# A change to a kernel

A Trainium2 kernel in Tile. Each change is traced through the code before it is run; then its result is given, and at the end why.

## The inputs

From the reference program:

~~~python
D_MODEL = 1024
BATCH = 1
SEQ = 4096
DEPTH = 1
HEAD_DIM = 64
MIX_WIDTH = D_MODEL
ATTN_WIDTH = MIX_WIDTH // 2
ATTN_Q_HEADS = ATTN_WIDTH // HEAD_DIM
ATTN_KV_HEADS = 2
KV_WIDTH = ATTN_KV_HEADS * HEAD_DIM
WINDOW = 128
ATTN_BLOCK = 128
RWKV_WIDTH = MIX_WIDTH // 4
RWKV_HEADS = RWKV_WIDTH // HEAD_DIM
DECAY_LORA = 64
ICLR_LORA = 64
RWKV_LN_EPS = 64e-5
GLA_VAL_WIDTH = MIX_WIDTH // 4
GLA_HEADS = 4
GLA_VAL_DIM = GLA_VAL_WIDTH // GLA_HEADS
GLA_KEY_WIDTH = GLA_VAL_WIDTH // 2
GLA_KEY_DIM = GLA_KEY_WIDTH // GLA_HEADS
GLA_GATE_LORA = 16
GLA_GATE_NORMALIZER = 16.0
GLA_CHUNK = 64
IN_SPLITS = (ATTN_WIDTH, KV_WIDTH, KV_WIDTH, ATTN_WIDTH,
             3 * RWKV_WIDTH, RWKV_WIDTH,
             GLA_KEY_WIDTH, GLA_KEY_WIDTH, GLA_VAL_WIDTH, GLA_VAL_WIDTH)
IN_WIDTH = 2 * ATTN_WIDTH + 2 * KV_WIDTH + 4 * RWKV_WIDTH + 2 * GLA_KEY_WIDTH + 2 * GLA_VAL_WIDTH
NORM_EPS = 1e-6
kernel_name = "hybrid_swa_rwkv7_gla_parallel_heads"
~~~

The reference program's inputs, by name, type and shape:

~~~text
x: float32 [1, 4096, 1024]
c: float32 [1, 1024]
ada_w: float32 [1, 1024, 3072]
ada_b: float32 [1, 3072]
norm_pre: float32 [1, 1024]
norm_post: float32 [1, 1024]
w_in: float32 [1, 1024, 3072]
w_out: float32 [1, 1024, 1024]
attn_sinks: float32 [1, 8]
rwkv_mu_rkv: float32 [1, 768]
rwkv_mu_w: float32 [1, 1024]
rwkv_mu_a: float32 [1, 1024]
rwkv_w0: float32 [1, 256]
rwkv_w1: float32 [1, 1024, 64]
rwkv_w2: float32 [1, 64, 256]
rwkv_a0: float32 [1, 256]
rwkv_a1: float32 [1, 1024, 64]
rwkv_a2: float32 [1, 64, 256]
rwkv_k_k: float32 [1, 256]
rwkv_k_a: float32 [1, 256]
rwkv_r_k: float32 [1, 4, 64]
rwkv_ln_w: float32 [1, 256]
rwkv_ln_b: float32 [1, 256]
gla_gk1: float32 [1, 1024, 16]
gla_gk2: float32 [1, 16, 128]
gla_gk_b: float32 [1, 128]
gla_norm_w: float32 [1, 64]
~~~

## The kernel

This version passes the check below. Parts that the changes do not touch are left out, as marked.

~~~python
import itertools
import math
from contextlib import ExitStack
import numpy as np
import concourse.bass as bass
import concourse.tile as tile
from concourse import mybir
from concourse._compat import with_exitstack
F16 = mybir.dt.float16
F32 = mybir.dt.float32
BF16 = mybir.dt.bfloat16
I32 = mybir.dt.int32
# ... lines 13 to 17 left out
P = 128
D = 1024
T = 4096
NT = 256
NS = T // NT
KD = D // P
HD = 64
EM05 = math.exp(-0.5)
LN2 = math.log(2.0)
GATE_LIMIT = 30.0
HOP, VL, AL, PL = 0.4, 0.2, 0.2, 0.06
EXP_TABLE, LN_TABLE = 1, 2
LIFT = {}
LAG = {"l": 150}
URGENT = 150
TILING_WAIT = 0.6
LANES = ((0.06, 1.04e-3, VL), (0.02, 1.0e-3, AL), (0.1, 2.3e-3, 0.0), (0.0, 1e-3 / 2.4, PL), (0.05, 0.0, 2.0))
SIZE = {F16: 2, BF16: 2, F32: 4, I32: 4}
ENGINES = ("PE", "DVE", "Activation", "Pool", "SP")
HOP_FROM = {"PE": 0.037, "DVE": 0.034, "Activation": 0.034, "Pool": 0.06, "SP": 0.6}
HOP_INTO = {"PE": 0.02, "Pool": 0.04, "SP": 0.03}
class Pool:
    def __init__(self, pool, bufs, held):
        self.pool, self.bufs, self.held = pool, bufs, held
    def tile(self, shape, dt, bufs=None, **kw):
        t = self.pool.tile(shape, dt, **kw) if bufs is None else self.pool.tile(shape, dt, bufs=bufs, **kw)
        self.held[t.tensor.name] = self.bufs if bufs is None else bufs
        return t
class Step:
    __slots__ = ("ins", "eng", "occ", "lat", "table", "array", "bytes", "half", "rank", "needs", "turn", "start", "end", "then", "joint")
class Order:
    def __init__(self, tc):
        self.tc, self.held, self.masks, self.lag, self.urgent, self.joint = tc, {}, {}, 0, 0, 0
        self.behind = None
        self.steps = []
        self.wrote, self.read, self.users, self.slots, self.known = {}, {}, {}, {}, set()
    def pool(self, pool, bufs=1):
        return Pool(pool, bufs, self.held)
    def region(self, ap):
# ... lines 57 to 63 left out
        row = math.prod(t.shape[1:]) * SIZE[t.dtype] // size
# ... lines 65 to 75 left out
    def note(self, eng, name, outs, ins, func, r):
        st = Step()
        st.ins, st.eng, st.table, st.array, st.bytes, st.then = r.ins, str(eng.engine).split(".")[-1], None, None, 0, []
        st.joint = self.joint
        st.half, st.rank = None, len(self.steps) + self.lag
        e, o = st.eng, outs[0]
        on_psum = [a for a in ins if str(a.tensor.space) == bass.MemoryType.PSUM]
        n = max(math.prod(a.shape[1:]) for a in [o, *ins[:1]])
        cols = len([a for a in ins[1:] if math.prod(a.shape[1:]) == 1]) if n > 1 else 0
        if e == "PE":
            f32, lhs = ins[0].dtype == F32, self.region(ins[0])
            n = math.prod(o.shape[1:])
            _, p0, p1, _ = self.region(o)
# ... lines 89 to 97 left out
        elif e == "SP":
            st.bytes = math.prod(ins[0].shape) * SIZE[ins[0].dtype]
            kb = st.bytes / 1024
            st.occ = 0.47
            st.lat = next((t for k, t in ((8, 1.9), (32, 2.0), (128, 2.3), (256, 2.6), (512, 3.5)) if kb <= k), 4.8)
# ... lines 103 to 119 left out
        else:
            if name == "tensor_reduce":
                n = math.prod(ins[0].shape[1:])
# ... lines 123 to 134 left out
        k, st.needs, st.turn = len(self.steps), {}, []
# ... lines 136 to 138 left out
        tiles = {a.tensor.name: a.tensor for a in [*outs, *ins]}
        if e == "SP" and self.behind is not None:
            st.turn.append(self.behind)
        def need(j, data=False):
            st.needs[j] = st.needs.get(j, False) or data
# ... lines 144 to 189 left out
        for k, st in enumerate(steps):
# ... lines 191 to 196 left out
        for k, st in enumerate(steps):
# ... lines 198 to 201 left out
        for k, st in enumerate(steps):
# ... lines 203 to 263 left out
        self.gate, self.at = None, 0
# ... lines 265 to 269 left out
        held = self.banks.setdefault(tag, [])
# ... lines 271 to 273 left out
class Lane:
    def __init__(self, model, eng, fixed, rate, late, serial=False):
        self.model, self.eng, self.fixed, self.rate, self.late, self.clock, self.table = model, eng, fixed, rate, late, 0.0, 0
        self.serial, self.busy = serial, []
    def __getattr__(self, name):
        f = getattr(self.eng, name)
        def call(*args, **kw):
# ... lines 281 to 285 left out
            outs = [aps[0].tensor.name] + ([kw["accum_out"].tensor.name] if kw.get("accum_out") is not None else [])
            accum = kw.get("accum_out")
            self.model.order.behind = self.model.gate if self.model.stage in ("c", "g") else None
            self.model.order.lag = LAG.get(self.model.stage, 0) - self.model.order.urgent
            self.model.order.note(self.eng, name, aps[:1] + ([] if accum is None else [accum]),
                                  [a for a in aps[1:] if a is not accum], next((a for a in args if isinstance(a, AF)), None), r)
            m, t = self.model, self.clock if self.serial else self.model.now
            for o in [a.tensor.name for a in aps[1:]] + outs:
                w, by = m.wrote.get(o, (0.0, self))
                t = t if by is self else max(t, w + HOP)
            for o in outs:
                t = max([t] + [v + HOP for by, v in m.read.get(o, {}).items() if by is not self])
            n = max(math.prod(a.shape[1:]) for a in aps[:2]) if name != "matmul" else math.prod(aps[0].shape[1:])
            if name in ("matmul", "transpose") and self.rate < 0.5e-3:
                n = math.prod(aps[0].shape[1:]) * (4 if aps[1].dtype == F32 else 1) * (1 if aps[0].shape[0] > 64 else 0.55)
# ... lines 301 to 309 left out
            else:
                at = 0
                for at, (a, b) in enumerate(self.busy):
# ... lines 313 to 319 left out
            end = t + took + self.late
            if name == "dma_start":
                size = math.prod(aps[0].shape) * SIZE[aps[0].dtype]
# ... lines 323 to 333 left out
for _n, _w in (("c", 8), ("bsh", 8), ("bsc", 8), ("npre", 8), ("muw", 8), ("mua", 8), ("mu", 6),
               ("a0", 2), ("kk", 2), ("ka", 2), ("rk", 2), ("lnw", 2), ("lnb", 2), ("gnw", 1)):
# ... lines 336 to 339 left out
def hybrid_kernel(ctx, tc, x, xc, rows, ada1, adaw, w1, wl, w2, wo, cst, abias, out):
    nc = tc.nc
    model = Model(tc)
    V = Lane(model, nc.vector, *LANES[0])
    S = Lane(model, nc.scalar, *LANES[1])
    G = Lane(model, nc.gpsimd, *LANES[2])
    PE = Lane(model, nc.tensor, *LANES[3], serial=True)
    SP = Lane(model, nc.sync, *LANES[4])
    def pool_of(at, name, bufs=1, **kw):
        return model.order.pool(at.enter_context(tc.tile_pool(name=name, bufs=bufs, **kw)), bufs)
    cp = pool_of(ctx, "const", 1)
    dp = pool_of(ctx, "dram", 1, space=DRAM)
    st = pool_of(ctx, "small", 3)
    first = cp.tile([P, 2 * P + NVC], F32, name="first")
    SP.dma_start(first, cst[:, 0 : 2 * P + NVC])
    ident, ones, vt = first[:, 0:P], first[:, P : 2 * P], first[:, 2 * P :]
    def vcol(name, j=None):
        a, b = VC[name]
        return vt[:, a:b] if j is None else vt[:, a + j : a + j + 1]
    expo = cp.tile([P, 8], F32, name="expo")
    V.memset(expo, -0.5)
    def rsqrt(y, v, n):
        G.tensor_tensor(y, v, expo[:, :n], op=ALU.pow)
    def pow2(sc, inv, ss):
        e = st.tile([P, 1], I32, tag="p2e", name="p2e")
        V.tensor_single_scalar(e, ss.bitcast(I32), 23, op=ALU.logical_shift_right)
        V.tensor_single_scalar(e, e, 1, op=ALU.add)
        V.tensor_single_scalar(e, e, 1, op=ALU.logical_shift_right)
        e2 = st.tile([P, 1], I32, tag="p2f", name="p2f")
        V.tensor_scalar(e2, e, -1, 204, op0=ALU.mult, op1=ALU.add)
        V.tensor_single_scalar(sc.bitcast(I32), e2, 23, op=ALU.logical_shift_left)
        V.tensor_single_scalar(e, e, 50, op=ALU.add)
        V.tensor_single_scalar(inv.bitcast(I32), e, 23, op=ALU.logical_shift_left)
    hscr = dp.tile([NS, P, 2 * KD * NT], F16, name="hscr")
    gscr = dp.tile([1, D], F32, name="gscr")
# ... lines 375 to 378 left out
    gs = cp.tile([P, KD], F32, name="gs")
    sh = cp.tile([P, KD], F32, name="sh")
    hscale = cp.tile([P, 1], F32, name="hscale")
    hinv = cp.tile([P, 1], F32, name="hinv")
    scol = cp.tile([P, KD], F32, name="scol")
    def load_w(hi, lo, inv, s32, src=None, gen=None, sp=None):
# ... lines 385 to 387 left out
            gen(s32)
        ss = st.tile([P, 1], F32, tag="wss", name="wss")
        S.activation(hi, s32, AF.Square, accum_out=ss)
        sp = mt("wssp") if sp is None else sp
        PE.matmul(sp[:, 0:1], ones, ss, start=True, stop=True)
        tot = st.tile([P, 1], F32, tag="wtot", name="wtot")
        V.tensor_copy(tot, sp[:, 0:1])
        sc = st.tile([P, 1], F32, tag="wsc", name="wsc")
        pow2(sc, inv, tot)
        S.activation(hi, s32, AF.Identity, scale=sc)
        V.scalar_tensor_tensor(lo, s32, sc, hi, op0=ALU.mult, op1=ALU.subtract)
    ps = pool_of(ctx, "ps", 1, space=PSUM)
    def pst(tag, name, bufs=1):
        bufs = 2 if tag == "pj" else bufs
        t = ps.tile([P, 512], F32, tag=tag, name=name, bufs=bufs)
        model.take(tag, bufs, t.tensor.name)
        return t
    def pjt(name):
        return pst("pj", name, 2)
    def mt(name):
        return pst("m", name)
    def mq(name):
        return pst("mq", name)
    wa = pool_of(ctx, "wa", 1)
    sp_ = pool_of(ctx, "shared", 1)
    def t_hT(name="hT"):
        return sp_.tile([P, 2, KD, NT], F16, tag="hT", name=name, bufs=2)
    def t_x(name="xt"):
        return sp_.tile([P, 2, D], F32, tag="xt", name=name, bufs=1)
    def t_A(shape, name, dt=F32):
        return sp_.tile(shape, dt, tag="AT", name=name, bufs=2)
    def wslot(name):
        return wa.tile([P, KD, 256], F16, tag="w", name=name, bufs=10)
    def run(steps):
        for _ in steps:
            pass
    def proj(po, W, c0, cw, hT):
        whi, wlo = W[0], W[1]
        n = 0
        for k in range(KD):
            for a, b in ((whi, 0), (whi, 1), (wlo, 0)):
                PE.matmul(po, a[:, k, c0 : c0 + cw], hT[:, b, k, :], start=(n == 0), stop=(n == 3 * KD - 1))
                n += 1
            yield
    def proj_tok(po, W, c0, cw, hT, t0):
        whi, wlo = W[0], W[1]
        n = 0
        for k in range(KD):
            for a, b in ((whi, 0), (wlo, 0), (whi, 1)):
                PE.matmul(po, hT[:, b, k, t0 : t0 + P], a[:, k, c0 : c0 + cw], start=(n == 0), stop=(n == 3 * KD - 1))
                n += 1
            yield
    E = [dict() for _ in range(NS)]
    burst = itertools.count(1)
    def joint(on=True):
        model.order.joint = next(burst) if on else 0
    live = []
    done = set()
    def streams(*lst):
        for rank, name, gen, i in lst:
            live.append([rank, i if i is not None else 0, name, gen(i), (), 0.0, ()])
    def emit():
        while live:
# ... lines 451 to 463 left out
            model.lift, model.stage, model.at = LIFT.get(best[2], 0), best[2], best[1]
            need = next(best[3], done)
# ... lines 466 to 476 left out
    S.activation(th, vcol("c"), AF.Tanh, scale=0.5)
    V.scalar_tensor_tensor(scol, th, 1.0, vcol("c"), op0=ALU.add, op1=ALU.mult)
    V.tensor_single_scalar(scol, scol, 0.5, op=ALU.mult)
    def gla_values(hT, W, vg, a, pv):
        if W["gv"][0].shape[-1] == 272:
            yield from proj_tok(pv[:, :272], W["gv"], 0, 272, hT, a * P)
        else:
            yield from proj_tok(pv[:, :256], W["gv"], 0, 256, hT, a * P)
            yield from proj_tok(pv[:, 256:272], W["gk1"], 0, 16, hT, a * P)
        S.activation(vg[:, a, 0:256], pv[:, :256], AF.Identity, scale=W["gv"][2])
        S.activation(vg[:, a, 256:272], pv[:, 256:272], AF.Identity, scale=W["gk1"][2])
    def gla_gate(vg, zlT, ga, gl, tile_of):
        zp = tile_of("zp")
        for a in range(2):
            PE.transpose(zp[:17, a * P : (a + 1) * P], vg[:, a, 256:273], ident)
# ... lines 492 to 499 left out
        S.activation(ga, ga, AF.Exp, scale=-1.0)
        S.activation(ga, ga, AF.Ln, bias=1.0)
        V.scalar_tensor_tensor(gl, gp[:, :NT], 0.0, ga, op0=ALU.min, op1=ALU.subtract)
    def gla_norm(osb, osq):
        S.activation(osq, osb, AF.Square)
# ... lines 505 to 508 left out
        rsqrt(orr, og, 8)
        o3 = osb.rearrange("p a (h n) -> p (a h) n", n=HD)
        V.tensor_tensor(o3, o3, orr.rearrange("p (g o) -> p g o", o=1).to_broadcast([P, 8, HD]), op=ALU.mult)
    def gla_mix(osb, dst, ot):
        for a in range(2):
            for b in range(2):
                PE.transpose(ot[:, b * NT + a * P : b * NT + (a + 1) * P], osb[:, a, b * P : (b + 1) * P], ident)
        S.activation(dst.rearrange("p b n -> p (b n)"), ot, AF.Identity, scale=vcol("gnw"))
    w_inv = [cp.tile([P, 1], F32, name=f"winv{n}") for n in range(8)]
    wo_ss = cp.tile([P, 2 * KD], F32, name="wo_ss")
    wo_sc = cp.tile([P, 1], F32, name="wo_sc")
    g_h = [cp.tile([P, 1], F32, name=f"gh{n}") for n in range(4)]
    lsc = cp.tile([P, 8], F32, name="lsc")
    fneg = cp.tile([P, 8], F32, name="fneg")
    fiv = cp.tile([P, 8], F32, name="fiv")
    k_sc = cp.tile([P, 2], F32, name="k_sc")
    kq_s = cp.tile([P, 1], F32, name="kq_s")
    kept = cp.tile([P, 392], F32, name="kept")
    bdm, gk2s, sinks = kept[:, 0:256], kept[0:17, 256:384], kept[:, 384:392]
    with ExitStack() as p1:
        soon = ("tables", "scolb", "uw", "w0p0", "w0p1", "one16", "mu_s", "mu_c", "a0h")
        late = ("td", "tf0", "tf1", "Sst0", "Sst1", "lnx")
        tags = ("gvh", "gvl", "xh", "b1", "gl", "bl", "cs", "ch", "gw", "zs", "gaw", "gacc", "zl0", "zl1", "zl2", "early",
                "zb1", "ta", "em", "ep", "zb0", "b2", "zb2", "kg", "kt", "egm", "egp", "qg", "vg", "c2", "middle",
                "AS", "osb", "c3", "KB", "ATm", "c1", "RA", "UV", "BK", "cd", "em0", "bon", "ysb", "rs", "Ss", "lasts")
        wk1 = {n: pool_of(p1, f"work1{n}", 1) for n in tags}
        class pp:
            @staticmethod
            def tile(shape, dt, name):
                return wk1["early" if name in soon else "lasts" if name in late else "middle"].tile(shape, dt, name=name)
        def wt(shape, name, bufs=1, dt=F32, tag=None):
            tag = tag or name
            return wk1[tag].tile(shape, dt, tag=tag, name=name, bufs=bufs)
        def b2(shape, name, dt=F32):
            return wt(shape, name, 3, dt, "b2")
        def b1(shape, name, dt=F32):
            return wt(shape, name, 3, dt, "b1")
        def cs2(shape, name, dt=F32):
            return wt(shape, name, 2, dt, "c2")
        def cs1(shape, name, dt=F32):
# ... lines 549 to 555 stand in the diff
            tag = tag or RING[next(stc)]
            if tag == "AT":
                if not atq:
                    t = t_A([P, 2, 1024], "stg")
                    atq.extend(t[:, a, :] for a in range(2))
                t = atq.pop(0)
            else:
                t = wt([P, 1024], "stg" + tag, 2 if tag in ("RA", "UV") else 1, tag=tag)
            return t
        tables = pp.tile([P, 771], F32, name="tables")
        masks = pp.tile([P, 3 * P + 32], F32, name="masks")
        w2s, a2s, w0s = tables[0:HD, 0:256], tables[:, 0:256], tables[0:HD, 256:512]
        CT, CTG = tables[:, 512:642], tables[:, 642:771]
# ... lines 569 to 574 left out
        def load_tokens(i, a):
            xh = wt([P, D], "xh", 1)
            SP.dma_start(xh, x[i * NT + a * P : i * NT + (a + 1) * P, :])
            E[i]["xh"] = xh
        def load_channels(i):
            xt = E[i]["xt"] = t_x().rearrange("p a d -> p (a d)").rearrange("p (k t) -> p k t", k=KD)
            SP.dma_start(xt, xc[i])
# ... lines 582 to 586 left out
        for name in ("gv", "gk1", "L", "k", "r", "v", "gqk"):
            inv = cp.tile([P, 1], F32, name="iv" + name)
            Wt[name] = (gvh, gvl, inv) if name in ("gv", "gk1") else (wslot(name + "h"), wslot(name + "l"), inv)
        def w_pieces(n):
            r = []
            for h in range(2):
                t = half_tile()
                SP.dma_start(t, w1[:, n * 2048 + h * 1024 : n * 2048 + (h + 1) * 1024])
                r.append((slice(4 * h, 4 * h + 4), t.rearrange("p (k c) -> p k c", k=4)))
            return r
        def split_w(name, pieces, cols=slice(0, 256), plain=False):
            hi, lo, inv = Wt[name][0][:, :, cols], Wt[name][1][:, :, cols], Wt[name][2]
            ss = st.tile([P, 2], F32, tag="wss2", name="wss2")
            m = len(pieces)
            for h, (ks, t) in enumerate(pieces):
                yield [t]
                S.activation(hi[:, ks], t, AF.Square, accum_out=ss[:, h : h + 1])
            yield [ss, "m"]
            sp = mt("wssp")
            PE.matmul(sp[:, 0:m], ones, ss[:, 0:m], start=True, stop=True)
            tot = st.tile([P, 1], F32, tag="wtot", name="wtot")
            V.tensor_reduce(tot, sp[:, 0:m], axis=AX.X, op=ALU.add)
            sc = st.tile([P, 1], F32, tag="wsc", name="wsc")
            pow2(sc, inv, tot)
            for ks, t in pieces:
                S.activation(hi[:, ks], t, AF.Identity, scale=sc)
                V.scalar_tensor_tensor(lo[:, ks], t, sc, hi[:, ks], op0=ALU.mult, op1=ALU.subtract)
            yield
        def finish_w(name):
            inv = Wt[name][2]
            V.tensor_scalar(inv, inv, hinv, None, op0=ALU.mult)
            if name in "rkv":
                n = "rkv".index(name)
                js = slice(2 * n, 2 * n + 2)
                V.tensor_scalar(mu_s[:, js], vcol("mu")[:, js], inv, None, op0=ALU.mult)
                V.tensor_scalar(mu_c[:, js], mu_c[:, js], inv, None, op0=ALU.mult)
            elif name == "gqk":
                V.tensor_single_scalar(gq_s, inv, 32.0 ** -0.5, op=ALU.mult)
            done.add(("W" + name, 0))
        gq_s = cp.tile([P, 1], F32, name="gq_s")
        mu_s = pp.tile([P, 6], F32, name="mu_s")
        mu_c = pp.tile([P, 6], F32, name="mu_c")
        V.tensor_scalar(mu_c, vcol("mu"), -1.0, 1.0, op0=ALU.mult, op1=ALU.add)
        x0 = t_x()
        for a in range(2):
            SP.dma_start(x0[:, a], x[a * P : (a + 1) * P, :])
        gvp = w_pieces(0)
        gks = wt([P, KD, 16], "gk1s", 1, tag="gl")
        SP.dma_start(gks, w1src(5))
        wlt = half_tile().rearrange("p (k c) -> p k c", k=KD)
        SP.dma_start(wlt, wl)
        def first_x():
            junk = wt([P, D], "xh", 1)
            ssx = st.tile([P, 2], F32, tag="ssx", name="ssx")
            for a in range(2):
                S.activation(junk, x0[:, a], AF.Square, accum_out=ssx[:, a : a + 1])
            msx = st.tile([P, 2], F32, tag="msx", name="msx")
            V.tensor_scalar(msx, ssx, 1.0 / D, 1e-6, op0=ALU.mult, op1=ALU.add)
            rsx = st.tile([P, 2], F32, tag="rsx", name="rsx")
            rsqrt(rsx, msx, 2)
            turned = []
            for a in range(2):
                V.tensor_scalar(x0[:, a], x0[:, a], rsx[:, a : a + 1], None, op0=ALU.mult)
            for n, tag in enumerate(("tr", "y", "sq", "pj")):
                tp = pst(tag, "tp").rearrange("p (a n) -> p a n", a=2)
                for kk in range(2):
                    k = 2 * n + kk
                    for a in range(2):
                        PE.transpose(tp[:, kk, a * P : (a + 1) * P], x0[:, a, k * P : (k + 1) * P], ident)
# ... lines 656 to 661 stand in the diff
            L32 = [(slice(4 * h, 4 * h + 4), half_tile(("BK", "UV")[h]).rearrange("p (k c) -> p k c", k=4)) for h in range(2)]
            for ks, t in L32:
                for k in range(4):
                    V.tensor_scalar(t[:, k, 128:192], wlt[:, ks.start + k, 0:64], vcol("muw", ks.start + k), None, op0=ALU.mult)
                    V.tensor_scalar(t[:, k, 192:256], wlt[:, ks.start + k, 64:128], vcol("mua", ks.start + k), None, op0=ALU.mult)
# ... lines 667 to 676 stand in the diff
                          start=k == 0, stop=k == KD - 1)
        run(early())
        load_constants()
        adr_s = cs2([P, 512], "adrow")
        S.copy(adr_s, adp)
        adt = mq("adt").rearrange("p (c j n) -> p c j n", c=4, j=4)
        for c4 in range(4):
            PE.transpose(adt[:, c4].rearrange("p j n -> p (j n)"), adr_s[:, c4 * P : (c4 + 1) * P], ident)
        def columns(j):
            return adt[:, :, j : j + 2, 0].rearrange("p c j -> p j c")
        gs0, sh0 = [cp.tile([P, KD], F32, name=n) for n in ("gs0", "sh0")]
        V.tensor_tensor(sh0.rearrange("p (j c) -> p j c", j=2), columns(0), vcol("bsh").rearrange("p (j c) -> p j c", j=2), op=ALU.add)
        V.tensor_tensor(gs0.rearrange("p (j c) -> p j c", j=2), columns(2), vcol("bsc").rearrange("p (j c) -> p j c", j=2), op=ALU.add)
        V.scalar_tensor_tensor(gs0, gs0, 1.0, vcol("npre"), op0=ALU.add, op1=ALU.mult)
        hs = st.tile([P, 4], F32, tag="hs", name="hs")
        junk8 = st.tile([P, KD], F32, tag="junk8", name="junk8")
        S.activation(junk8, gs0, AF.Square, scale=math.sqrt(2048.0), accum_out=hs[:, 0:1])
        S.activation(junk8, sh0, AF.Square, scale=math.sqrt(2.0), accum_out=hs[:, 1:2])
        V.tensor_add(hs[:, 2:3], hs[:, 0:1], hs[:, 1:2])
        hp = mt("hp")
        PE.matmul(hp[:, 0:1], ones, hs[:, 2:3], start=True, stop=True)
        V.tensor_copy(hs[:, 3:4], hp[:, 0:1])
# ... lines 699 to 707 stand in the diff
                yield from split_w(name, p)
                finish_w(name)
        lnb8 = pp.tile([P, 1], F32, name="lnb8")
        V.memset(lnb8, 8.0 * LN2)
        a0h = pp.tile([P, 2], F32, name="a0h")
        V.tensor_single_scalar(a0h, vcol("a0"), 0.5, op=ALU.mult)
        kkh = pp.tile([P, 2], F32, name="kkh")
        V.tensor_single_scalar(kkh, vcol("kk"), 0.5, op=ALU.mult)
        kah = pp.tile([P, 2], F32, name="kah")
        V.tensor_single_scalar(kah, vcol("ka"), 0.5, op=ALU.mult)
        kam = pp.tile([P, 2], F32, name="kam")
        V.tensor_scalar(kam, vcol("ka"), -0.5, 1.0, op0=ALU.mult, op1=ALU.add)
        lnx = pp.tile([P, 4], F32, name="lnx")
        for b in range(2):
            for hb in range(2):
                for n, nm in enumerate(("lnw", "lnb")):
                    V.tensor_copy(lnx[64 * b : 64 * b + 64, 2 * n + hb : 2 * n + hb + 1], vcol(nm, b)[64 * hb : 64 * hb + 64])
# ... lines 725 to 734 left out
        for j in range(2):
            V.tensor_copy(w0p[j], w0s)
            V.tensor_tensor(w0s, w0s, w0p[j], op=ALU.subtract)
            V.tensor_scalar(w0p[j], w0p[j], ident[0:HD, j : j + 1], None, op0=ALU.mult)
        V.tensor_add(w0p[0], w0p[0], w0p[1])
        V.scalar_tensor_tensor(w0p[1], w0s, ident[0:HD, 2:3], w0p[0], op0=ALU.mult, op1=ALU.add)
# ... lines 741 to 745 left out
        gmax = cp.tile([P, 1], F32, name="gmax")
# ... lines 747 to 753 left out
        def square(s32, to, cols=None):
            z = split_tile().rearrange("p c h n -> p (c h n)")
            if cols is None:
                S.activation(z[:, 0:512], s32, AF.Square, accum_out=to)
            else:
                S.activation(z[:, 0 : 2 * cols].rearrange("p (a n) -> p a n", a=2),
                             s32.rearrange("p (a n) -> p a n", a=2)[:, :, 0:cols], AF.Square, accum_out=to)
# ... lines 761 to 776 left out
        def group(k, c):
            left, right = [wt([P, 512], "cs", 2).rearrange("p (h n) -> p h n", h=2) for _ in range(2)]
# ... lines 779 to 784 left out
            def parts(t, p, m):
# ... lines 786 to 788 left out
                S.activation(z[:, :, 0, :], t, AF.Identity, scale=wo_sc)
                V.scalar_tensor_tensor(z[:, :, 1, :], t, wo_sc, z[:, :, 0, :], op0=ALU.mult, op1=ALU.subtract)
# ... lines 791 to 795 left out
            V.tensor_tensor(w11, w12, w11, op=ALU.subtract)
            V.tensor_tensor(w12, w22, w12, op=ALU.subtract)
            yield [left]
            parts(left, 3, 2)
            V.tensor_tensor(w22, w22, w11, op=ALU.subtract)
            V.tensor_tensor(w21, w21, w22, op=ALU.subtract)
            yield [right]
            parts(right, 5, 2)
        def stage_c(i):
            yield [("c", i - 1), ("vg", i)]
            for n in ((0,), (1, 2), (3,), (4, 5), (6,))[i] if i < 5 else ():
# ... lines 807 to 819 left out
                for j in range(4):
# ... lines 821 to 823 left out
                    S.activation(z[:, 0], s32, AF.Identity, scale=sc)
                    V.scalar_tensor_tensor(z[:, 1], s32, sc, z[:, 0], op0=ALU.mult, op1=ALU.subtract)
# ... lines 826 to 843 left out
        def stage_g(_):
            for g in range(2):
                acc = wt([P, 4, P], "gacc", 1)
                for n in range(4):
                    yield [("q2", 4 * g + n)]
                    for h in range(2):
                        aw = wt([P, 4, P], "gaw", 2)
                        SP.dma_start(aw, adaw[2 * g + n // 2, :, 4 * h : 4 * h + 4, (n % 2) * P : (n % 2 + 1) * P])
                        yield [aw]
                        G.tensor_tensor(aw, aw, scol[:, 4 * h : 4 * h + 4].rearrange("p (k o) -> p k o", o=1).to_broadcast([P, 4, P]),
                                        op=ALU.mult)
                        G.tensor_tensor(aw[:, 0:2, :], aw[:, 0:2, :], aw[:, 2:4, :], op=ALU.add)
                        if h:
                            G.tensor_tensor(aw[:, 0, :], aw[:, 0, :], acc[:, n, :], op=ALU.add)
                        G.tensor_tensor(acc[:, n, :], aw[:, 0, :], aw[:, 1, :], op=ALU.add)
                yield [acc, "m"]
                gp2 = mt("gp2")
                PE.matmul(gp2, ones, acc.rearrange("p n c -> p (n c)"), start=True, stop=True)
                gr = acc.rearrange("p n c -> p (n c)")
                V.tensor_copy(gr[0:1, :], gp2[0:1, :])
                SP.dma_start(gscr[:, g * 512 : (g + 1) * 512], gr[0:1, :])
        def stage_a(i):
            yield [("a", i - 1), ("p", i - 2)]
            e = E[i]
            if i == 0:
                hT = e["hT"] = t_hT()
                hf = x0.rearrange("p a d -> p (a d)").rearrange("p (k t) -> p k t", k=KD)
                for kp, tp in enumerate(turned):
                    ks = slice(2 * kp, 2 * kp + 2)
                    for kk in range(2):
                        k = 2 * kp + kk
                        S.activation(hf[:, k], tp[:, kk], AF.Identity, scale=gs0[:, k : k + 1], bias=sh0[:, k : k + 1])
                    S.activation(hT[:, 0, ks], hf[:, ks], AF.Identity, scale=hscale)
                    V.scalar_tensor_tensor(hT[:, 1, ks], hf[:, ks], hscale, hT[:, 0, ks], op0=ALU.mult, op1=ALU.subtract)
                    yield
                SP.dma_start(hscr[i], hT.rearrange("p a k t -> p (a k t)"))
                return
            ssx = st.tile([P, 2], F32, tag="ssx", name="ssx")
            for a in range(2):
                load_tokens(i, a)
                yield [e["xh"]]
                S.activation(e["xh"], e["xh"], AF.Square, accum_out=ssx[:, a : a + 1])
            load_channels(i)
            xt = e["xt"]
            yield [ssx]
            msx = st.tile([P, 2], F32, tag="msx", name="msx")
            V.tensor_scalar(msx, ssx, 1.0 / D, 1e-6, op0=ALU.mult, op1=ALU.add)
            rsx = st.tile([P, 2], F32, tag="rsx", name="rsx")
            rsqrt(rsx, msx, 2)
            yield [rsx, xt, "tr"]
            rb = pst("tr", "rb")[:, :NT]
            for a in range(2):
                PE.transpose(rb[:, a * P : (a + 1) * P], rsx[:, a : a + 1].to_broadcast([P, P]), ident)
            hT = t_hT()
            e["hT"] = hT
            for h in range(2):
                ks = slice(4 * h, 4 * h + 4)
                V.tensor_tensor(xt[:, ks], xt[:, ks], rb.rearrange("p (o t) -> p o t", o=1).to_broadcast([P, 4, NT]), op=ALU.mult)
            for kp in range(KD // 2):
                ks = slice(2 * kp, 2 * kp + 2)
                for k in (2 * kp, 2 * kp + 1):
                    S.activation(xt[:, k], xt[:, k], AF.Identity, scale=gs[:, k : k + 1], bias=sh[:, k : k + 1])
                S.activation(hT[:, 0, ks], xt[:, ks], AF.Identity)
                V.tensor_sub(hT[:, 1, ks], xt[:, ks], hT[:, 0, ks])
                yield [xt]
            SP.dma_start(hscr[i], hT.rearrange("p a k t -> p (a k t)"))
        def stage_p(i):
            yield [("a", i), ("p", i - 1), ("r", i - 2)]
            e = E[i]
            hT = e["hT"]
# ... lines 914 to 916 left out
            for a in range(2):
                yield ["pj"]
                yield from gla_values(hT, Wt, vg, a, pjt("pv"))
            done.add(("vg", i))
            yield [("WL", 0), Wt["L"][1], "pj"]
            lp = pjt("lp")
            for b in (1, 0):
                yield from proj(lp[:, b * NT : (b + 1) * NT], Wt["L"], b * P, P, hT)
            bl = wt([P, NT + 1], "bl", 2)
            e["bl"] = bl
            S.activation(bl[:, 1 : NT + 1], lp[:, NT : 2 * NT], AF.Identity, scale=Wt["L"][2])
# ... lines 928 to 933 left out
            V.scalar_tensor_tensor(x1, lp[:, 0:NT], Wt["L"][2], bl[:, 0:NT], op0=ALU.mult, op1=ALU.add)
# ... lines 935 to 938 left out
            for n, nm in ((1, "k"), (0, "r"), (2, "v")):
                zb[n] = wt([P, 2, NT + 1], f"zb{n}", 1)
                yield [("W" + nm, 0), Wt[nm][1], "pj"]
                zz = pjt("zz")
                for b in range(2):
                    yield from proj(zz[:, b * NT : (b + 1) * NT], Wt[nm], b * P, P, hT)
# ... lines 945 to 951 left out
                for b in range(2):
                    S.activation(zs[:, b, 1 : NT + 1], zz[:, b * NT : (b + 1) * NT], AF.Identity,
                                 scale=mu_s[:, 2 * n + b : 2 * n + b + 1])
# ... lines 955 to 960 left out
            yield [("Wgqk", 0), Wt["gqk"][1], "pj"]
            gqk = pjt("gqk")
            for b in range(2):
                yield from proj(gqk[:, b * NT : (b + 1) * NT], Wt["gqk"], b * P, P, hT)
# ... lines 965 to 968 left out
            V.scalar_tensor_tensor(qg, gqk[:, 0:NT].rearrange("p (a n) -> p a n", a=2), gq_s, e["egp"][:, :, 1:129],
                                   op0=ALU.mult, op1=ALU.mult)
            V.scalar_tensor_tensor(kg, gqk[:, NT : 2 * NT].rearrange("p (a n) -> p a n", a=2), Wt["gqk"][2],
                                   e["egm"][:, :, 1:129], op0=ALU.mult, op1=ALU.mult)
        def stage_d(i):
            e = E[i]
            half = (slice(0, 64), slice(64, 128))
# ... lines 976 to 996 left out
            S.activation(egm, cgc, AF.Exp, scale=-1.0)
# ... lines 998 to 1022 left out
            cw = [pst(tag, "cw")[:, 0:260] for tag in ("m", "tr")]
# ... lines 1024 to 1053 left out
        def stage_qa(i):
# ... lines 1055 to 1060 left out
            sq = b2([P, 2, NT], "sq")
# ... lines 1062 to 1078 left out
            KB = wt([P, 2, 4, 2, HD], "KB", 1)
            RA = wt([P, 2, 4, 2, HD], "RA", 2)
# ... lines 1081 to 1101 left out
            AT = t_A([P, 2, 4, 2, P], "AT")
# ... lines 1103 to 1127 left out
        def stage_qb(i):
            yield [("qa", i), ("qb", i - 1)]
            adr, AT = E[i]["adr"], E[i]["AT"]
# ... lines 1131 to 1160 left out
        def stage_qc(i):
            yield [("qb", i), ("qc", i - 1)]
            AT, ATm = E[i]["AT"], E[i]["ATm"]
# ... lines 1164 to 1274 left out
        def stage_v(i):
# ... lines 1276 to 1279 left out
            sq = b2([P, 2, NT], "sq2")
            half = (slice(0, 64), slice(64, 128))
            V.scalar_tensor_tensor(sq[:, 0, :], r_[:, 0, :], vcol("rk", 0), k2[:, 0, :], op0=ALU.mult, op1=ALU.mult)
            for h in range(2):
                V.scalar_tensor_tensor(sq[half[1 - h], 1, :], r_[half[h], 1, :], vcol("rk", 1)[half[h]], k2[half[h], 1, :],
                                       op0=ALU.mult, op1=ALU.mult)
            UV = wt([P, 2, 4, 2, HD], "UV", 2)
            bon = wt([P, 2, NT], "bon", 2)
            e["UV"], e["bon"] = UV, bon
            yield [zb[2], "mq"]
            vp = mq("vp").rearrange("p (a b h n) -> p a b h n", a=2, b=2, h=2)
            for a in range(2):
                for b in range(2):
                    PE.transpose(vp[:, a, b].rearrange("p h n -> p (h n)"), v_[:, b, a * P : (a + 1) * P], ident)
            for hb in range(2):
                for par in range(2):
                    S.copy(UV[half[hb], hb, par:4:2], vp[half[par], :, :, hb, :])
            yield [sq, "mq", "at"]
            for b, bp in enumerate(head_sums(sq, "bp")):
                V.tensor_mul(bon[:, b, :], bp, v_[:, b, :])
        def stage_k(i):
            yield [("q2", i - 1), ("z", i)]
            e = E[i]
            KB = e["KB"]
            BK = e["BK"] = wt([P, 2, 4, 2, HD], "BK", 1)
            half = (slice(0, 64), slice(64, 128))
            for b in range(2):
                yield [KB, "mq"]
                kp_ = mq("kp").rearrange("p (c h n) -> p c h n", c=4, h=2)
                for c in range(4):
                    PE.transpose(kp_[:, c].rearrange("p h n -> p (h n)"), KB[:, b, c].rearrange("p s n -> p (s n)"), ident)
                S.copy(BK[:, 0, :, b, :], kp_[:, :, 0, :])
                for s in range(2):
                    S.copy(BK[half[1 - s], 1, :, b, :], kp_[half[s], :, 1, :])
        def stage_q2(i):
            e = E[i]
            yield [("qc", i), ("v", i)]
            UV, AT, RA, cd, em0, bon, tf = [e[n] for n in ("UV", "AT", "RA", "cd", "em0", "bon", "tf")]
            yield [tf, "sq"]
            ysb = wt([P, 8, HD], "ysb", 1)
            yp = pst("y", "yp").rearrange("p (c b n) -> p c b n", c=4, b=2)
            half = (slice(0, 64), slice(64, 128))
            heads = [(b, hb) for b in range(2) for hb in range(2)]
            for c in range(4):
# ... lines 1324 to 1326 left out
                if c == 0 and i > 0:
                    V.tensor_tensor(Sc, Sc, em0.to_broadcast([P, 2, HD]), op=ALU.mult)
                    yield [Sc, "sq"]
                rp = pst("sq", "rp")[:, 0:P].rearrange("p (b n) -> p b n", b=2)
                for b, hb in heads:
                    PE.matmul(rp[half[1 - hb], b, :], AT[half[hb], hb, c, b, 0:64], UV[half[hb], hb, c, b, :],
                              start=(b == 0), stop=False)
                for b, hb in heads:
                    PE.matmul(rp[half[1 - hb], b, :], RA[half[hb], b, c, 0, :], Sc[half[hb], b, :], start=False, stop=(b == 1))
                    PE.matmul(yp[half[hb], c, b, :], RA[half[hb], b, c, 1, :], Sc[half[hb], b, :],
# ... lines 1337 to 1339 left out
                yield [rs, "sq"]
                up = pst("sq", "up")[:, 0:P].rearrange("p (b n) -> p b n", b=2)
# ... lines 1342 to 1344 left out
                for hb in range(2):
                    S.copy(UV[half[1 - hb], hb, c], up[half[1 - hb]])
                yield [UV, "sq", ("k", i)]
                BK = e["BK"]
                sp_ = pst("sq", "sp")[:, 0:P].rearrange("p (b n) -> p b n", b=2)
                for b, hb in heads:
                    PE.matmul(sp_[half[hb], b, :], BK[:, hb, c, b, :], UV[:, hb, c, b, :], start=(b == 0), stop=(b == 1))
# ... lines 1352 to 1354 left out
                for b, hb in heads:
                    PE.matmul(yp[half[hb], c, b, :], AT[:, hb, c, b, 64:128], UV[:, hb, c, b, :], start=False,
                              stop=(c == 3 and b == 1))
                yield [Sn, "sq"]
# ... lines 1359 to 1367 left out
            rsqrt(yr, ve, 8)
            V.tensor_tensor(ysb, ysb, mv[:, :, 0].rearrange("p (g o) -> p g o", o=1).to_broadcast([P, 8, HD]), op=ALU.subtract)
# ... lines 1370 to 1372 left out
            for c in range(4):
                PE.transpose(yt[:, c].rearrange("p h n -> p (h n)"), ysb[:, 2 * c : 2 * c + 2, :].rearrange("p b n -> p (b n)"),
                             ident)
            mix = ysb.rearrange("p (b c) n -> p b (c n)", b=2)
            for b, hb in heads:
                S.activation(mix[half[hb], b].rearrange("p (c n) -> p c n", c=4), yt[half[b], :, hb, :], AF.Identity,
                             scale=lnx[half[b], hb : hb + 1], bias=lnx[half[b], 2 + hb : 3 + hb])
            V.tensor_add(mix, mix, bon)
            SP.dma_start(mscr[i][:, 0 : 2 * NT], mix.rearrange("p b n -> p (b n)"))
            E[i] = {n: E[i][n] for n in ("bl", "zl")}
        streams((9, "l", stage_l, None), (9, "g", stage_g, None))
        for i in range(NS):
            streams((0, "q2", stage_q2, i), (1, "k", stage_k, i), (2, "qc", stage_qc, i), (3, "qb", stage_qb, i),
                    (4, "qa", stage_qa, i), (5, "v", stage_v, i), (6, "r", stage_r, i), (7, "w", stage_d, i),
                    (8, "a", stage_a, i), (9, "c", stage_c, i), (10, "p", stage_p, i))
        emit()
        model.order.pin()
    def pool2(name):
        return pool_of(ctx, name, 1, reuse_waits="tile")
    pools = {n: pool2("work2" + n) for n in (
        "q", "kT", "vt", "w5", "w6", "ab", "v4", "pr", "mxa", "ag", "mtp", "mxb", "sm1", "o1", "o6", "o4", "o5", "ov")}
    def wt(shape, name, bufs=1, dt=F32):
        return pools[name].tile(shape, dt, tag=name, name=name, bufs=bufs)
    def t_k():
        return wt([P, 2, 2, NT + P], "kT", 2, F16), wt([P, 2, P], "vt", 1), [wt([P, 4, P], "v4", 5) for _ in range(2)]
    ab = pools["ab"].tile([P, 8, 256], BF16, name="ab")
    Wq = []
    def load_2(n, h, l):
        SP.dma_start(h.rearrange("p k c -> p (k c)"), wscr[n, :, 0])
        SP.dma_start(l.rearrange("p k c -> p (k c)"), wscr[n, :, 1])
        return h, l, w_inv[n]
    def stage_w(_):
# ... lines 1405 to 1413 left out
        a32 = t_x("a32").rearrange("p a (k c) -> p (a k) c", c=256)
# ... lines 1415 to 1418 left out
    def stage_v(_):
        nc.scalar.dma_start(gn, gscr[0:1, :].to_broadcast([P, D]))
        for a in range(2):
            SP.dma_start(xo, rows[1 + a : 2 + a, :].to_broadcast([P, D]))
            yield [xo]
            V.tensor_tensor(gn, gn, xo, op=(ALU.add, ALU.mult)[a])
    F = [dict() for _ in range(NS)]
    fi = cp.tile([1, 1], I32, name="fi")
    def flag_tile():
        fp = mt("fp")
        PE.transpose(fp[:1, :P], gmax, ident)
# ... lines 1430 to 1433 left out
    def load_h(i):
        if i < NS and "hT" not in F[i]:
            F[i]["hT"] = t_hT()
            SP.dma_start(F[i]["hT"].rearrange("p a k t -> p (a k t)"), hscr[i])
    def qkv(i):
# ... lines 1439 to 1441 left out
        hT = f["hT"]
        yield [hT]
# ... lines 1444 to 1448 left out
        yield from heads_of(hT, q, kT, vt_, pjt, mq if i > 1 else pjt)
        spread_values(vt_, v4, i)
        done.add(("qkv", i))
    def heads_of(hT, q, kT, vt_, pj, pv):
        lohi = (slice(0, 64), slice(64, 128))
        yield ["pj"]
        kp = pj("kp")
        yield from proj(kp[:, :NT], Wq[2], 0, P, hT)
        model.order.urgent = URGENT
        for kv in range(2):
            sl = lohi[kv]
            for o in lohi:
                S.activation(kT[o, kv, 0, P:], kp[sl, :NT], AF.Identity, scale=kq_s[sl])
            for o in lohi:
                V.scalar_tensor_tensor(kT[o, kv, 1, P:], kp[sl, :NT], kq_s[sl], kT[sl, kv, 0, P:],
                                       op0=ALU.mult, op1=ALU.subtract)
        model.order.urgent = 0
        for n in range(2):
            yield ["pj"]
            qp = pj("qp")
            for b in range(2):
                yield from proj(qp[:, b * NT : (b + 1) * NT], Wq[n], b * P, P, hT)
            model.order.urgent = URGENT
            for kv in range(2):
                hi, lo = lohi[kv], lohi[1 - kv]
                d = q[:, kv, 2 * n : 2 * n + 2, :].rearrange("p b n -> p (b n)")
                S.activation(d[hi], qp[hi], AF.Identity, scale=2.0**-13)
                V.scalar_tensor_tensor(d[lo], qp[hi], 2.0**-13, d[hi], op0=ALU.mult, op1=ALU.subtract)
            model.order.urgent = 0
        yield ["mq" if pv is mq else "pj"]
        vp = pv("vp")
        for a in range(2):
            yield from proj_tok(vp[:, a * P : (a + 1) * P], Wq[2], P, P, hT, a * P)
        model.order.urgent = URGENT
        S.activation(vt_.rearrange("p a n -> p (a n)"), vp[:, :NT], AF.Identity, scale=Wq[2][2])
# ... lines 1484 to 1489 left out
    def gates(i):
# ... lines 1491 to 1493 left out
        yield from gates_of(f["hT"], ag, pjt)
        done.add(("gates", i))
    def gates_of(hT, ag, pj):
        for n in range(4):
            yield ["pj"]
            gp_ = pj("gp")
            for b in range(2):
                yield from proj(gp_[:, b * NT : (b + 1) * NT], Wq[3 + n], b * P, P, hT)
# ... lines 1502 to 1516 left out
    def attend(q, kT, vblk, mx, a, first, before=None, sct=("at", "sq"), ovt=("tr", "m", "y", "mq")):
# ... lines 1518 to 1520 left out
        for jp in range(2):
            for kv in range(2):
# ... lines 1523 to 1529 left out
                for jj in range(2):
                    h = kv * 4 + 2 * jp + jj
                    V.tensor_tensor_reduce(pr[kv][:, 2 * jp + jj, k0:], sc[:, jj, k0:], ab[:, h, k0:], scale=1.0,
                                           scalar=sinks[:, h : h + 1], op0=ALU.add, op1=ALU.max,
                                           accum_out=m[:, h : h + 1])
# ... lines 1535 to 1542 left out
        for h in range(8):
            S.activation(pr[h // 4][:, h % 4, k0:], pr[h // 4][:, h % 4, k0:], AF.Exp, bias=nm[:, h : h + 1],
                         scale=lsc[:, h : h + 1], accum_out=sm[:, h : h + 1])
# ... lines 1546 to 1598 left out
    def stage_m(i):
# ... lines 1600 to 1609 left out
        for j in range(2):
# ... lines 1611 to 1614 left out
            if i < NS - 1:
                junk = blocks[(len(split) + j) % len(blocks)].rearrange("p a k n -> p (a k n)")
            else:
                junk = wt([P, 4, 256], "pr", 3).rearrange("p j n -> p (j n)").bitcast(F16)[:, 0:D]
# ... lines 1619 to 1626 left out
        V.tensor_tensor(s1, a21, a22, op=ALU.add)
        V.tensor_tensor(a21, a11, a21, op=ALU.subtract)
        yield [msc, *last(3)]
        block(i, 0)
        V.tensor_tensor(a11, s1, a11, op=ALU.subtract)
# ... lines 1632 to 1634 left out
        V.tensor_tensor(a12, a12, a11, op=ALU.subtract)
# ... lines 1636 to 1748 left out
        S.activation(junk, yv, AF.Square, scale=oi, accum_out=sy)
# ... lines 1750 to 1753 left out
        V.scalar_tensor_tensor(yv, yv, ry, gn, op0=ALU.mult, op1=ALU.mult)
# ... lines 1755 to 1898 left out
def _consts():
    i = np.arange(P)
    f = np.float32
    ident = np.eye(P, dtype=f)
# ... lines 1903 to 1929 left out
def _layout(inp):
# ... lines 1931 to 1945 left out
    aw = g["ada_w"][0]
# ... lines 1947 to 1950 left out
    aq, ak, av, ag, rkv, rg, gq, gk, gv, gg = [w[:, o[n] : o[n + 1]] for n in range(10)]
# ... lines 1952 to 1965 left out
    ident, ones, masks, bd, ctr, ctg, abt = _consts()
# ... lines 1967 to 1972 left out
def kernel(**inputs):
# ... lines 1974 to 1977 left out
    args = [nc.dram_tensor(n, a.shape, mybir.dt.from_np(a.dtype), kind="ExternalInput").ap() for n, a in arrays.items()]
    args.append(nc.dram_tensor("out_0", (T, D), F32, kind="ExternalOutput").ap())
# ... lines 1980 to 1983 left out
~~~

## The check

Each version is built for the chip and then run in the instruction-level simulator with its race detector on. The run must end, and the outputs must be finite and agree with the reference within bounds. A version can fail by a data race, a semaphore race, a deadlock, NaN or inf, wrong values, a read of memory that it has not written, or a refusal by the build. The simulator fills memory that was never written with NaN and refuses most reads of bytes that still belong to an earlier tile. Tile gives a tile its slot at its first write; tiles of one tag take their slots in the order in which the code first writes them, while other ready work may be reordered; a deadlock over slots is found when the kernel is built.

## Change 1, to the kernel above

~~~diff
--- before.py
+++ after.py
@@ -549,7 +549,7 @@
             return wt(shape, name, 4, dt, "c1")
         def cs3(shape, name, dt=F32):
             return wt(shape, name, 2, dt, "c3")
-        RING = ("RA", "UV", "KB", *["AT"] * 4, "RA", "RA", "UV", "KB", *["AT"] * 4, "RA", "RA", "UV", "KB")
+        RING = ('RA', 'UV', 'KB', 'RA', 'UV', 'RA', 'BK', 'AT', 'AT', 'AT', 'AT', 'RA', 'UV', 'KB', 'UV', 'RA', 'BK', 'AT', 'AT', 'AT', 'AT', 'AT', 'AT', 'RA', 'UV')
         stc = itertools.count()
         atq = []
         def half_tile(tag=None):
@@ -656,6 +656,7 @@
                 turned.append(tp)
             return turned
         turned = first_x()
+        soon_w = [(name, w_pieces(n)) for name, n in (('k', 2), ('r', 3))]
         def early():
             yield from split_w("gv", gvp)
             yield from split_w("gk1", [(slice(0, KD), gks)], slice(256, 272))
@@ -667,10 +668,12 @@
                 V.tensor_sub(t[:, :, 0:128], wlt[:, ks, :], t[:, :, 128:256])
                 yield
             yield from split_w("L", L32)
+            for name, p in soon_w:
+                yield from split_w(name, p)
         adp = pst("at", "adp")
         for n in range(2 * KD):
             k, half = n // 2, n % 2
-            aw = wa.tile([P, 1024], F32, tag="w", name="aw", bufs=10) if n < KD else half_tile()
+            aw = wa.tile([P, 1024], F32, tag="w", name="aw", bufs=10) if n < 4 else half_tile()
             SP.dma_start(aw, ada1[half, k])
             for j in (2 * half, 2 * half + 1):
                 PE.matmul(adp[32 * j : 32 * j + 32, :], scolb[:, k, :], aw[:, (j % 2) * 512 : (j % 2 + 1) * 512],
@@ -699,9 +702,9 @@
         pow2(hscale, hinv, hs[:, 3:4])
         V.tensor_scalar(gs, gs0, hscale, None, op0=ALU.mult)
         V.tensor_scalar(sh, sh0, hscale, None, op0=ALU.mult)
-        for name in ("gv", "gk1", "L"):
+        for name in ("gv", "gk1", "L", *(name for name, _ in soon_w)):
             finish_w(name)
-        late = [(name, w_pieces(n)) for name, n in (("k", 2), ("r", 3), ("v", 4), ("gqk", 1))]
+        late = [(name, w_pieces(n)) for name, n in (('v', 4), ('gqk', 1))]
         model.gate = len(model.order.steps) - 1
         def stage_l(_):
             for name, p in late:
~~~

### Trace

1. Hunks in order.
   - RING becomes a 25-entry list. It drives tags RA, UV, KB, BK and AT of `half_tile`.
   - `soon_w` loads k and r pieces (4 half tiles) right after `first_x()`.
   - `early()` ends with `split_w` for k and r (tags wss2, wtot, wsc, PSUM "m").
   - The ada loop uses tag "w" for n < 4 instead of n < 8, so 12 half tiles come from RING.
   - `finish_w` covers k and r early; `late` keeps v and gqk (4 half tiles).

2. RING consumption, by hand. An explicit tag short-circuits `tag or RING[next(stc)]`, so L32 takes no entry. The old count is 2 (gvp) + 1 (wlt) + 8 + 8 = 19, equal to the old list's 19 entries, so no unseen caller takes one. The new count is 2 + 1 + 4 + 12 + 4 = 23, and the list has 25. No StopIteration or IndexError arises; two entries stay unused.

3. Assignment.
   - gvp: RA, UV. wlt: KB.
   - k: RA, UV. r: RA, BK.
   - ada n=4..7: AT. n=8 RA, n=9 UV, n=10 KB, n=11 UV, n=12 RA, n=13 BK, n=14 and 15 AT.
   - late: AT four times.
   
   Slots: `2 if tag in ("RA", "UV") else 1`, so BK and KB have one slot each. AT packs two halves in each of two slots.

4. Tag "w": bufs=10. First writes now are four aw, then the wslots of L, k and r (six) fill the rest. The v and gqk wslots follow and wait for the aw tiles to be consumed. That fits, and explains the smaller n bound. `finish_w("k")` and `finish_w("r")` run after `hinv` and after `mu_c` is set, so no read of an unwritten column comes from that hunk.

5. AT: n=4,5 in one tile, n=6,7 in the second, n=14,15 in the third, then v and gqk. The third waits for the matmuls of n=4,5, which need nothing later. That ring closes by itself.

6. BK, one slot, first writes in code order: r's second piece (by `soon_w`), ada n=13, then L32[0] (`half_tile(("BK", "UV")[h])`, written in `early()` after the loop). Question: can r's piece be freed before L32[0] is needed? Its readers are all in `split_w("r", p)`: the Square activation, then Identity and the subtract. Those are traced after `yield from split_w("L", L32)`.

7. Code position alone is no proof, because ready work may be moved. The question is whether split r can move ahead of L. Its first reader writes `accum_out=ss[:, h : h + 1]`, and ss comes from `st.tile([P, 2], F32, tag="wss2", name="wss2")`. The first writes of tag wss2 go in code order: gv, gk1, L, k, r. So r's ss cannot be first written until L's ss is. L's ss is first written by the Square activation over L32[0], which needs L32[0] to have been filled by `V.tensor_scalar(t[:, k, 128:192], ...)`. The PSUM tile `sp = mt("wssp")` of tag "m" repeats the same order.

8. Follow the chain. L32[0] needs the BK slot after n=13. The n=13 DMA needs that slot after r's second piece. That piece is released only after split r. Split r's ss waits for L's ss. L's ss waits for L32[0]. The chain returns to its start, and no line breaks it: the BK count is 1, and three wss2 slots do not alter first-write order.

9. Other places. KB: n=10 waits for wlt, whose readers are the L32 fills, including `V.tensor_sub(t[:, :, 0:128], wlt[:, ks, :], ...)`; those of L32[0] wait for the same BK slot. RA: r's first piece takes gvp's slot after split gv; n=8 then needs split k or split r, both behind L by wss2 order. So n=8 never loads either, and adp never finishes. In the old list no half tile but L32[0] used BK, and the RA, UV and KB waits of the ada halves ended at split gv or the L fills, which were free to go ahead.

10. Weighing. The remaining changes look consistent in shape, indices and initialisation, so no race, NaN or wrong value is suspected before this point. The BK/wss2 cycle holds on every schedule that keeps first-write order within a tag. The forecast is a deadlock over slots, found when the kernel is built. The remaining doubt is small: left-out lines could affect only the order model, not the single BK slot.

Verdict before the run: it deadlocks (chance of passing: 4 in 100).

### Result

The version deadlocked.

~~~text
DeadlockException: Deadlock detected!
Tile stgKB_367 (needed by I-368, InstDMACopy from kernel.py::283) is waiting for a slot of tag 'KB' of pool 'work1KB' (bufs=1); all of that tag's slots are held by stgKB_288.
If the tiles on a line above must be live at the same time, raise bufs= for their tag or give some of them another tag.
  line 1983, in kernel: with tile.TileContext(nc) as tc:
~~~

## Trying a fix

Steps 6 to 9 already found it. `stgKB_288` is `wlt`, and `stgKB_367`, loaded by I-368 at kernel.py::283, is the tile of ada n=10, refused the one slot of tag 'KB' in pool 'work1KB' (bufs=1) because step 8's BK cycle keeps the L32 fills from finishing with `wlt`.

~~~diff
--- before.py
+++ after.py
@@ -550,5 +550,5 @@
         def cs3(shape, name, dt=F32):
             return wt(shape, name, 2, dt, "c3")
-        RING = ('RA', 'UV', 'KB', 'RA', 'UV', 'RA', 'BK', 'AT', 'AT', 'AT', 'AT', 'RA', 'UV', 'KB', 'UV', 'RA', 'BK', 'AT', 'AT', 'AT', 'AT', 'AT', 'AT', 'RA', 'UV')
+        RING = ('RA', 'UV', 'KB', 'RA', 'UV', 'AT', 'AT', 'AT', 'AT', 'BK', 'UV', 'RA', 'AT', 'AT', 'RA', 'AT', 'AT', 'RA', 'KB', 'AT', 'AT', 'AT', 'AT')
         stc = itertools.count()
         atq = []
~~~

Both r pieces now share one AT tile. BK and UV serve ada n=6 and n=7, needing at most split gv, so L32 gets its slots. The other AT tile and the RA slot of gv circulate among ada tiles; KB comes last, at n=15, after the L fills. No ada load needs split k or r. The 23 entries match 23 calls. The risk is an effect of the left-out order model, or a second fault hidden by this deadlock. Chance of passing: 79 in 100.

The patched version passed the check.

The run confirms that the reordered RING builds and that the patched version passes; it was not run on a chip. The patch cures the fault and keeps the early k and r loads and splits and the smaller n bound. It gives up one AT tile to r's pieces, so the ada halves n=9 and n=10 wait for the matmuls of n=4 and n=5. The moved entries were tested only together.

## Why change 1 failed

The rule is the check's statement that tiles of one tag are first written in code order; the slot counts stand in `half_tile`. In a tag with one slot, the release of a holder may therefore not depend, directly or through other tags, on anything later in that tag; with more slots, while all are held, at least one holder must be free of a dependence on a tile of that tag that is still waiting for a slot. Before the change no weight piece of the ring sat in BK, so L32[0] found that slot empty, and the one KB half that waited for `wlt`, n=15, was let in after the L fills.

On a chip. The build stops while the instructions are being ordered, so no program exists and nothing reaches a chip.

The trace in hindsight. Steps 6 to 8 decided it, and step 9 reached the reported KB wait. The counts of 19 and 25 entries and 23 uses, and the tag assignment, hold on a recount. Step 9's claim that n=8 never loads follows by the same order, yet the message prints only the KB wait. Step 4's "explains the smaller n bound" is a guess at intent. Which link the scheduler met first is not shown. The patched version supports the reading, since it frees BK and RA from waits on the later splits. It also moves the KB half from n=10 to n=15, behind the ada halves whose BK and UV slots the L fills need, so the run does not show which of the moved entries was enough.

To carry over. When staging buffers are reassigned among shared tags, list first writes per tag in code order and follow each holder's release; here a piece released only after a later split took the slot an earlier split still needed.
